# A change to a kernel

A Trainium2 kernel in Tile. Each change is traced through the code before it is run; then its result is given, and at the end why.

## The inputs

From the reference program:

~~~python
D_MODEL = 2048
BATCH = 1
SEQ = 256
DEPTH = 2
DEC_BATCH = 1
DEC_SEQ = 32
PAST_LEN = 512
CHUNK = 64
N_A_LAYERS = (DEPTH + 1) // 2
N_C_LAYERS = DEPTH // 2
MLSTM_HEADS = 8
MLSTM_DV = D_MODEL // MLSTM_HEADS
MLSTM_DK = MLSTM_DV // 2
MLSTM_WIDTH = MLSTM_HEADS * MLSTM_DV
MLSTM_QK_WIDTH = MLSTM_HEADS * MLSTM_DK
LRU_WIDTH = D_MODEL
LRU_BLOCKS = 16
LRU_BLOCK = LRU_WIDTH // LRU_BLOCKS
CONV_W = 4
LRU_C = 8.0
IN_A_SPLITS = (MLSTM_QK_WIDTH, MLSTM_QK_WIDTH, MLSTM_WIDTH, MLSTM_WIDTH, MLSTM_HEADS, MLSTM_HEADS, LRU_WIDTH, LRU_WIDTH)
IN_A_WIDTH = 2 * MLSTM_QK_WIDTH + 2 * MLSTM_WIDTH + 2 * MLSTM_HEADS + 2 * LRU_WIDTH
OUT_A_WIDTH = MLSTM_WIDTH + LRU_WIDTH
RWKV_HEAD = 64
RWKV_HEADS = D_MODEL // RWKV_HEAD
DECAY_LORA = 96
AAA_LORA = 96
GATE_LORA = 256
RWKV_GN_EPS = 64e-5
D_FF = 4 * D_MODEL
DN_ALPHA = (2 * DEPTH) ** 0.25
DN_BETA = (8 * DEPTH) ** -0.25
LN_EPS = 1e-5
kernel_name = 'hybrid_mlstm_rglru_rwkv7_stream_step'
F32 = jnp.float32
~~~

The reference program's inputs, by name, type and shape:

~~~text
x_prompt: float32 [1, 256, 2048]
x_sample: float32 [1, 32, 2048]
state_mlstm_C: float32 [1, 1, 8, 128, 256]
state_mlstm_n: float32 [1, 1, 8, 128]
state_mlstm_m: float32 [1, 1, 8]
state_lru_conv: float32 [1, 1, 3, 2048]
state_lru_h: float32 [1, 1, 2048]
state_rwkv_shift: float32 [1, 1, 2048]
state_rwkv_S: float32 [1, 1, 32, 64, 64]
a_w_in: float32 [1, 2048, 10256]
a_b_ig: float32 [1, 8]
a_b_fg: float32 [1, 8]
a_mlstm_norm: float32 [1, 2048]
a_conv_w: float32 [1, 4, 2048]
a_conv_b: float32 [1, 2048]
a_lru_wa: float32 [1, 16, 128, 128]
a_lru_ba: float32 [1, 2048]
a_lru_wx: float32 [1, 16, 128, 128]
a_lru_bx: float32 [1, 2048]
a_lru_lambda: float32 [1, 2048]
a_w_out: float32 [1, 4096, 2048]
c_mu: float32 [1, 6, 2048]
c_w_r: float32 [1, 2048, 2048]
c_w_k: float32 [1, 2048, 2048]
c_w_v: float32 [1, 2048, 2048]
c_w0: float32 [1, 2048]
c_w1: float32 [1, 2048, 96]
c_w2: float32 [1, 96, 2048]
c_a0: float32 [1, 2048]
c_a1: float32 [1, 2048, 96]
c_a2: float32 [1, 96, 2048]
c_g1: float32 [1, 2048, 256]
c_g2: float32 [1, 256, 2048]
c_k_k: float32 [1, 2048]
c_k_a: float32 [1, 2048]
c_r_k: float32 [1, 32, 64]
c_gn_g: float32 [1, 2048]
c_gn_b: float32 [1, 2048]
c_w_o: float32 [1, 2048, 2048]
ln1_g: float32 [2, 2048]
ln1_b: float32 [2, 2048]
ln2_g: float32 [2, 2048]
ln2_b: float32 [2, 2048]
mlp_w1: float32 [2, 2048, 8192]
mlp_w2: float32 [2, 8192, 2048]
~~~

## The kernel

This version passes the check below. Parts that the changes do not touch are left out, as marked.

~~~python
from contextlib import ExitStack
import concourse.bass as bass
import concourse.tile as tile
from concourse import mybir
from concourse._compat import with_exitstack
F32 = mybir.dt.float32
F32R = mybir.dt.float32r
I32 = mybir.dt.int32
AF = mybir.ActivationFunctionType
OP = mybir.AluOpType
PSUM = bass.MemoryType.PSUM
D = 2048
NP, NS = 256, 32
N = NP + NS
KT = D // 128
KS = 8
H = 8
NFF = 64
C = 64
NC = 5
W = NC * C
PAIRS = 16
ALPHA = (2 * 2) ** 0.25
LN_EPS = 1e-5
GN_EPS = 64e-5
DECAY = 0.6065306597126334
GROUPS = [(0, 1), (2, 3, 4), (5, 6, 7), (8, 9, 10), (11, 12, 13), (14, 15)]
MAGIC = 1597463007.0
VEC = ['ln1_g0', 'ln1_b0', 'ln2_g0', 'ln2_b0', 'ln1_g1', 'ln1_b1', 'ln2_g1', 'ln2_b1',
       'mnorm', 'cw0', 'cw1', 'cw2', 'cw3', 'cb', 'lba', 'lbx', 'lam', 'h0',
       'mu0', 'mu1', 'mu2', 'mu3', 'mu4', 'mu5', 'w0', 'a0', 'kk', 'ka', 'rk', 'gng', 'gnb', 'shift']
VI = {n: i for i, n in enumerate(VEC)}
CI, CONE, CBLK, CCEN, CM2, CMB, CD0, CEND = 0, 128, 256, 384, 512, 640, 672, 992
@with_exitstack
def stream_step(ctx: ExitStack, tc: tile.TileContext, I, O):
    nc = tc.nc
    V, A, G, PE, SP = nc.vector, nc.scalar, nc.gpsimd, nc.tensor, nc.sync
    def pool(name, bufs=1, side=None, **kw):
        st = ExitStack()
        if side is not None:
            kw['side'] = side
        p = st.enter_context(tc.tile_pool(name=name, bufs=bufs, reuse_waits="tile", **kw))
        return st, p
# ... lines 44 to 50 left out
    cst = const.tile([128, CEND], F32, name="cst")
    vec = const.tile([128, len(VEC), KT], F32, name="vec")
# ... lines 53 to 59 left out
    def vcol(name, k):
        return vec[:, VI[name], k:k + 1]
    def vrow(name):
        return vec[:, VI[name], :]
    def tt(out, a, b, op, eng=None):
        (eng or V).tensor_tensor(out=out, in0=a, in1=b, op=op)
    def ts(out, a, s1, s2, op0, op1, eng=None):
        (eng or V).tensor_scalar(out=out, in0=a, scalar1=s1, scalar2=s2, op0=op0, op1=op1)
    def stt(out, a, s, b, op0, op1, eng=None):
        (eng or V).scalar_tensor_tensor(out=out, in0=a, scalar=s, in1=b, op0=op0, op1=op1)
    def gmul(out, a, b):
        tt(out, a, b, OP.mult, eng=G)
    def gadd(out, a, b):
        tt(out, a, b, OP.add, eng=G)
    def act(out, a, f, bias=None, scale=None):
        kw = {}
        if bias is not None:
            kw['bias'] = bias
        if scale is not None:
            kw['scale'] = scale
        return A.activation(out, a, f, **kw)
    def copy(out, a):
        act(out, a, AF.Copy)
    def mm(out, lhsT, rhs, start=True, stop=True):
        PE.matmul(out, lhsT, rhs, start=start, stop=stop, skip_group_check=True)
    def rsqrt(y, t, x, eng):
        ts(y.bitcast(I32), x.bitcast(I32), -0.5, MAGIC, OP.mult, OP.add, eng=eng)
        for _ in range(3):
            tt(t, y, y, OP.mult, eng=eng)
            if eng is V:
                stt(t, t, -0.5, x, OP.mult, OP.mult)
                stt(y, t, 1.5, y, OP.add, OP.mult)
            else:
                tt(t, t, x, OP.mult, eng=eng)
                ts(t, t, -0.5, 1.5, OP.mult, OP.add, eng=eng)
                tt(y, y, t, OP.mult, eng=eng)
    def slab(src, kt, m, eng=None):
        return run1(slab_g(src, kt, m, eng))
    def slab_g(src, kt, m, eng=None):
        raw = wp.tile([128, KS, 128], F32, name="raw", bufs=3)
        hi = wp.tile([128, KS, 128], F32R, name="whi", bufs=3)
        lo = wp.tile([128, KS, 128], F32R, name="wlo", bufs=3)
        r, h, l = (x[:, :kt, :m] for x in (raw, hi, lo))
        SP.dma_start(r, src)
        with tc.high_priority(offset=AHEAD):
            copy(h, r)
        yield
        with tc.high_priority(offset=AHEAD):
            tt(l, r, h.bitcast(F32), OP.subtract, eng=eng)
        return h, l
    def slab_in(src, pool_, tag, w):
        raw = wp.tile([128, KS, 128], F32, name="raw", bufs=3)
        SP.dma_start(raw, src)
        hi, lo = ([pool_.tile([128, N], F32R, name=f"{c}s", tag=tag, bufs=32)[:, :256].rearrange("p (a b) -> p a b", a=2)
                   for _ in range(KS // 2)] for c in "hl")
        w += [(hi[k // 2][:, k % 2], lo[k // 2][:, k % 2]) for k in range(KS)]
        for j in range(KS // 2):
            r = raw[:, 2 * j:2 * j + 2]
            copy(hi[j], r)
            yield
            tt(lo[j], r, hi[j].bitcast(F32), OP.subtract)
    def split(x, pool_, tag, eng=None):
        return run1(split_g(x, pool_, tag, eng))
    def run1(g):
        try:
            while True:
                next(g)
        except StopIteration as e:
            return e.value
    def split_g(x, pool_, tag, eng=None):
        h = pool_.tile([128, N], F32R, name="h" + tag, tag=tag, bufs=32)
        l = pool_.tile([128, N], F32R, name="l" + tag, tag=tag, bufs=32)
        copy(h, x)
        yield
        tt(l, x, h.bitcast(F32), OP.subtract, eng=eng)
        return h, l
    def mm3(ps, w, x, start, stop):
        (wh, wl), (xh, xl) = w, x
        mm(ps, wh, xh, start, False)
        mm(ps, wh, xl, False, False)
        mm(ps, wl, xh, False, stop)
    def dense(srcs, xs, m=128):
        ps = psum.tile([128, 512], F32, name="ps", bufs=NPS)
        n = len(xs)
        for s, src in enumerate(srcs):
            kt = min(KS, n - s * KS)
            wh, wl = slab(src, kt, m)
            for k in range(kt):
                g = s * KS + k
                mm3(ps[:m, :N], (wh[:, k, :], wl[:, k, :]), xs[g], g == 0, g == n - 1)
        return ps[:m, :N]
    def load2(pl, src, bufs):
        raw = pl.tile([128, 2, 128], F32, name="raw2", bufs=bufs)
        SP.dma_start(raw, src)
        return raw
    def split2(pl, raw, bufs):
        hi = pl.tile([128, 2, 128], F32R, name="whi2", bufs=bufs)
        lo = pl.tile([128, 2, 128], F32R, name="wlo2", bufs=bufs)
        copy(hi, raw)
        tt(lo, raw, hi.bitcast(F32), OP.subtract)
        return hi, lo
    opened = [0]
    rnd = [0]
    def hold():
        while opened[0] == 2:
            yield
        opened[0] += 1
    def free():
        opened[0] -= 1
    def dense_g(srcs, xs, m=128, step=4, rest=1):
        yield from hold()
        ps = psum.tile([128, 512], F32, name="ps", bufs=NPS)
# ... lines 172 to 183 left out
    def step(on):
        for g in list(on):
            try:
                next(g)
            except StopIteration:
                on.remove(g)
    def stream(gens, width):
        return list(gens), width, []
    def run(*streams, n=0):
        rnd[0] = 0
        while any(gens or on for gens, _, on in streams[n:]):
            rnd[0] += 1
            for gens, width, on in streams:
                while gens and len(on) < width:
                    on.append(gens.pop(0))
                step(on)
    NPS, NPM = 3, 5
    AHEAD = 300
    SUBK = (0,)
    SUBL = range(0, KT, 2)
    NLO = 3
    VPRE = 2
    def pm():
        return psum.tile([128, 512], F32, name="pm", tag="m", bufs=NPM)
    CF = 2
    class Norm:
        def __init__(self, tp):
            self.tp, self.ys = tp, []
            self.acc, self.sqa, self.cen = (tp.tile([128, N], F32, name=n, bufs=1) for n in ("acc", "sqa", "cen"))
        def tmp(self, name):
            return self.tp.tile([128, N], F32, name=name, tag="lnt", bufs=5)
        def before(self, x, scale=None):
            if len(self.ys) >= CF:
                if scale:
                    stt(x, x, scale, self.cen, OP.mult, OP.subtract)
                else:
                    tt(x, x, self.cen, OP.subtract)
            elif scale:
                ts(x, x, scale, None, OP.mult, OP.bypass)
        def add(self, y):
            k = len(self.ys)
            self.ys.append(y)
            if k == 1:
                gadd(self.acc, self.ys[0], y)
            elif 1 < k < CF:
                gadd(self.acc, self.acc, y)
            if k == CF - 1:
                pc = pm()[:, :N]
                mm(pc, ones, self.acc)
                act(self.cen, pc, AF.Copy, scale=1.0 / (128 * CF))
                for j in range(CF):
                    tt(self.ys[j], self.ys[j], self.cen, OP.subtract)
                    self.sums(j)
            elif k >= CF:
                self.sums(k)
        def sums(self, k):
            y = self.ys[k]
            sq = self.sqa if k == 0 else self.tmp("sq")
            act(sq, y, AF.Square)
            if k == KT - 1:
                self.sql = sq
            elif k == 1:
                gadd(self.acc, self.ys[0], y)
            elif k:
                gadd(self.acc, self.acc, y)
            if 0 < k < KT - 1:
                gadd(self.sqa, self.sqa, sq)
        def finish(self, gname, bname, out, mid=lambda k: [], subv=(0,)):
# ... lines 252 to 258 left out
            sm = tp.tile([96, 6, 3], F32, name="sm", bufs=2)
            sa = tp.tile([96, 6], F32, name="sa", bufs=2)
            copy(sa[:, 0:3], st[:, 0:3])
            act(sa[:, 3:6], st[:, 3:6], AF.Copy, bias=D * LN_EPS)
            e = tp.tile([96, 2, 3, 128], F32, name="e", bufs=1)
            delta = tp.tile([128, N], F32, name="delta", bufs=1)
            rstd = tp.tile([128, N], F32, name="rstd", bufs=1)
            def spread(i, y, scale):
                act(e[:, i], y.unsqueeze(2).to_broadcast([96, 3, 128]), AF.Copy, scale=scale)
                p = pm()[:, :N]
                for j in range(3):
                    PE.transpose(p[:, 96 * j:96 * j + 96], e[:, i, j], ident[:96, :96])
                return p
            with tc.manual_schedule():
# ... lines 273 to 288 left out
                def apply(k):
                    y = ys[k]
                    tt(y, y, rstd if k else prs, OP.mult)
                    yield
                    if k:
                        act(y, y, AF.Identity, bias=vcol(bname, k), scale=vcol(gname, k))
                        yield
                    else:
                        ts(y, y, vcol(gname, k), vcol(bname, k), OP.mult, OP.add)
                    yield from out(k, y)
                on = []
                for k in range(KT):
                    y = ys[k]
                    if k:
                        tt(y, y, delta, OP.subtract, eng=V if k in subv else G)
                    on.append(apply(k))
                    step(on)
                    on += mid(k)
                while on:
                    step(on)
    class Lead:
        def __init__(self, srcs, pool_, tag):
            self.srcs, self.pt = srcs, (pool_, tag)
            self.w = [[] for _ in srcs]
        def ahead(self):
            for src, w in list(zip(self.srcs, self.w))[:3]:
                run1(slab_in(src[0], *self.pt, w))
        def mid(self, k):
            i = MID.get(k)
            if i is None:
                return []
            return [slab_in(self.srcs[i][1], *self.pt, self.w[i]) if i == 2 else self.second(i)]
        def second(self, i):
            h, l = yield from slab_g(self.srcs[i][1], KS, 128)
            self.w[i] += [(h[:, j], l[:, j]) for j in range(KS)]
        def product(self, xs):
            ps = [psum.tile([128, 512], F32, name="ps", bufs=NPS)[:, :N] for _ in range(3)]
# ... lines 326 to 334 left out
            def fourth():
                p = psum.tile([128, 512], F32, name="ps", bufs=NPS)[:, :N]
                for k in range(KT):
                    mm3(p, w[k], xs[k], k == 0, k == KT - 1)
                return p
            return [lambda p=p: p for p in ps] + [fourth]
    MID = {1: 0, 5: 1, 10: 2}
# ... lines 342 to 344 left out
    def win(n):
        return [I['win'][n, s] for s in range(2)]
    gw = [small.tile([128, 2, KS, 40], dt, name=f"gw{i}") for i, dt in enumerate((F32, F32R, F32R))]
    wq = []
    for s in range(4):
        xt = small.tile([128, 4, N], F32, name="xin", bufs=4)
# ... lines 351 to 355 left out
        elif s < 3:
            wq.append(slab(win(0)[s - 1], KS, 128))
        for k in range(4):
            xb.append(split(xt[:, k], bp, "B"))
    gb = small.tile([40, 1], F32, name="gb")
    SP.dma_start(gb, I['gb'])
    m0 = keep.tile([8, 1], F32, name="m0")
    SP.dma_start(m0, I['m0'])
    SP.dma_start(vec, I['vec'])
    pg = psum.tile([128, 512], F32, name="ps", bufs=NPS)[:40, :N]
    pq0 = psum.tile([128, 512], F32, name="ps", bufs=NPS)[:, :N]
# ... lines 367 to 371 left out
    ig = small.tile([8, N], F32, name="ig")
    act(ig, pg[0:8], AF.Identity, bias=gb[0:8])
    fg = small.tile([40, N], F32, name="fg")
    act(fg[32:40], pg[32:40], AF.Identity, bias=gb[32:40])
    lx = small.tile([8, N], F32, name="lx")
    V.tensor_copy(lx, fg[32:40])
    z = small.tile([8, N], F32, name="z")
    stt(z, lx, -1.0, lx, OP.mult, OP.max)
    act(z, z, AF.Exp, scale=-1.0)
    def log1p(out, z, t1, t2):
        ts(t1, z, 2.0, None, OP.add, OP.bypass)
        V.reciprocal(out=t1, in_=t1)
        tt(t1, t1, z, OP.mult)
        tt(t2, t1, t1, OP.mult)
        ts(out, t2, 1.0 / 17, None, OP.mult, OP.bypass)
        for j in (15, 13, 11, 9, 7, 5, 3):
            stt(out, out, 1.0 / j, t2, OP.add, OP.mult)
        stt(out, out, 1.0, t1, OP.add, OP.mult)
        ts(out, out, 2.0, None, OP.mult, OP.bypass)
    g1 = small.tile([8, N], F32, name="g1")
    g2 = small.tile([8, N], F32, name="g2")
    lf = small.tile([8, N], F32, name="lf")
    log1p(lf, z, g1, g2)
    stt(lf, lx, 0.0, lf, OP.min, OP.subtract)
    one8 = small.tile([8, N], F32, name="one8")
    V.memset(one8, 1.0)
    bcum = small.tile([8, N], F32, name="bcum")
    gmax = small.tile([8, N], F32, name="gmax")
    rr = keep.tile([8, N], F32, name="rr")
    rows = keep.tile([8, 2 * N + NS], F32, name="rows")
    for lo, hi, init in ((0, NP, 0.0), (NP, N, m0)):
        V.tensor_tensor_scan(out=bcum[:, lo:hi], data0=one8[:, lo:hi], data1=lf[:, lo:hi], initial=0.0,
                             op0=OP.mult, op1=OP.add)
    tt(rr, ig, bcum, OP.subtract)
    for lo, hi, init in ((0, NP, 0.0), (NP, N, m0)):
        V.tensor_tensor_scan(out=gmax[:, lo:hi], data0=one8[:, lo:hi], data1=rr[:, lo:hi], initial=init,
                             op0=OP.mult, op1=OP.max)
# ... lines 409 to 411 left out
    mo = small.tile([8, 2], F32, name="mo")
# ... lines 413 to 416 left out
    cap = keep.tile([128, 256], F32, name="cap")
    SP.dma_start(cap, I['cap'])
    rT = keep.tile([128, 3, 8], F32, name="rT")
    lc = keep.tile([128, 6, KT], F32, name="lc")
    u0 = small.tile([128, 3, KT], F32, name="u0")
# ... lines 422 to 431 left out
    convst = keep.tile([128, KT, 3], F32, name="convst")
    SP.dma_start(convst, I['conv'])
    convo = keep.tile([128, KT, 6], F32, name="convo")
    lruo = keep.tile([128, KT, 2], F32, name="lruo")
    nout = keep.tile([128, H, 2], F32, name="nout")
# ... lines 437 to 440 left out
    def ft(name, w=N, tag="ft", bufs=6):
        return tp.tile([128, w], F32, name=name, tag=tag, bufs=bufs)
    def mlstm_in(h):
# ... lines 444 to 464 left out
        bc = tp.tile([128, 2 * N + NS], F32, name="bc", bufs=2)
        SP.dma_start(bc, bass.AP(tensor=drows.tensor, offset=drows.offset + h * (2 * N + NS),
                                 ap=[[0, 128], [1, 2 * N + NS]]))
        c0 = tp.tile([128, 257], F32, name="c0", bufs=2)
# ... lines 469 to 471 left out
    def mlstm(h, t):
        bc, c0, q, k = t['bc'], t['c0'], t['q'], t['k']
        kv = tp.tile([128, 3, 385], F32, name="kv", bufs=1)
        kw = tp.tile([128, 3, 128], F32, name="kw", bufs=1)
        ws = tp.tile([128, 3], F32, name="ws", bufs=2)
# ... lines 477 to 485 left out
        wt = tp.tile([128, 416], F32, name="wt", bufs=1)
# ... lines 487 to 491 left out
        qw = tp.tile([128, NS], F32, name="qw", bufs=2)
# ... lines 493 to 500 left out
        for i in range(3):
# ... lines 502 to 508 left out
            mm(p[:, NP:], l, qw, False, True)
            pn.append(p)
        rec = ft("rec")
        stt(rec, pn[2], -1.0, bc[:, N:2 * N], OP.mult, OP.max)
        tt(rec, rec, pn[2], OP.max)
        V.reciprocal(out=rec, in_=rec)
        hv = []
        for i in range(2):
            x = ft(f"hv{i}")
            tt(x, pn[i], rec, OP.mult)
            hv.append(x)
        for s in range(2):
            pc = pm()[:, :257]
# ... lines 522 to 526 left out
            co = tp.tile([128, 257], F32, name="co", bufs=2)
# ... lines 528 to 553 left out
    PADW = NP + NS + 6
    XW = PADW - 3
    def fl(name):
        return tp.tile([128, PADW], F32, name=name, tag="fl", bufs=16)
    def lru_in(g):
# ... lines 559 to 564 left out
        wg = tp.tile([128, 256], F32, name="wg", bufs=2)
# ... lines 566 to 596 left out
        V.tensor_tensor_scan(out=h[:, :NP], data0=a[:, :NP], data1=ti[:, :NP], initial=0.0, op0=OP.mult, op1=OP.add)
        s = slice(NP + 3, XW)
        V.tensor_tensor_scan(out=h[:, s], data0=a[:, s], data1=ti[:, s], initial=vcol('h0', g),
                             op0=OP.mult, op1=OP.add)
# ... lines 601 to 625 left out
    X = [xpool.tile([128, N], F32, name=f"x{k}") for k in range(KT)]
# ... lines 627 to 630 left out
    for n in range(KT):
        xr = tp.tile([128, N], F32, name="xres", tag="lnt", bufs=5)
# ... lines 633 to 638 left out
    def to_b(dst):
        def f(k, y):
            dst.append((yield from split_g(y, bp, "B")))
        return f
    def mlp(layer, xs, first):
        for qd in range(4):
            hp, tag = (cp, "C") if qd % 2 == 0 else (dp, "D")
            hs = []
            for j in range(16):
                ps = first.pop(0)() if first else dense(w1s[layer][qd * 16 + j], xs)
                r = tp.tile([128, N], F32, name="relu", tag="lnt", bufs=5)
                act(r, ps, AF.Relu)
                stt(r, ps, 0.0, r, OP.max, OP.mult)
                hs.append(split(r, hp, tag))
            for n in range(KT):
                if qd == 3:
                    norm.before(X[n])
                ps = dense([I['w2'][layer, n, qd * 2 + s] for s in range(2)], hs)
                if qd == 0:
                    stt(X[n], X[n], ALPHA, ps, OP.mult, OP.add)
                else:
                    tt(X[n], X[n], ps, OP.add)
                if qd == 3:
                    norm.add(X[n])
    xd = tc.dram_tile([KT, 128, N], F32, name="xd")
    xp = tc.dram_tile([KT, 128, N], F32, name="xp")
    kd = tc.dram_tile([PAIRS, 128, N], F32, name="kd")
    S16 = [tc.dram_tile([len(g), NC, 128, 32], F32, name=f"t16{q}") for q, g in enumerate(GROUPS)]
    ST = [tc.dram_tile([128, NC, 2, 32], F32, name=f"t{p}") for p in range(PAIRS)]
    zero = tp.tile([128, N], F32, name="zero", tag="lnt", bufs=5)
    V.memset(zero, 0.0)
    for t, k in [(t, len(g)) for t, g in zip(S16, GROUPS)] + [(t, 2) for t in ST]:
        SP.dma_start(bass.AP(tensor=t.tensor, offset=t.offset, ap=[[160 * k, 128], [160, k], [1, 160]]),
                     zero[:, None, :160].to_broadcast([128, k, 160]))
    st_m, tm = pool("mix", side="right")
    sho = tm.tile([128, KT, 2], F32, name="sho")
    def shift(xx, x, k):
        tt(xx[:, 1:], x[:, :N - 1], x[:, 1:], OP.subtract, eng=G)
        ts(xx[:, 0:1], x[:, 0:1], -1.0, None, OP.mult, OP.bypass, eng=G)
        tt(xx[:, NP:NP + 1], vcol('shift', k), x[:, NP:NP + 1], OP.subtract, eng=G)
    rc = const.tile([128, 6, KT], F32, name="rc")
    ts(rc[:, 0], vrow('w0'), 0.5, None, OP.mult, OP.bypass)
    ts(rc[:, 1], vrow('a0'), 0.5, None, OP.mult, OP.bypass)
    ts(rc[:, 2], vrow('ka'), 0.5, None, OP.mult, OP.bypass)
    ts(rc[:, 3], vrow('ka'), -0.5, 1.0, OP.mult, OP.add)
    ts(rc[:, 4], vrow('mu2'), -1.0, 1.0, OP.mult, OP.add)
    tt(rc[:, 5], vrow('mu2'), vrow('shift'), OP.mult)
    xk, xw, xa, xg, xv, xr = ([] for _ in range(6))
    def first_mix(k, x):
        m = tm.tile([128, N], F32, name="mx", bufs=4)
        act(m, x, AF.Identity, scale=rc[:, 4, k:k + 1])
        yield
        mu = vcol('mu2', k)
        ts(m[:, NP:NP + 1], m[:, NP:NP + 1], rc[:, 5, k:k + 1], None, OP.add, OP.bypass, eng=G)
        stt(m[:, 1:NP], x[:, :NP - 1], mu, m[:, 1:NP], OP.mult, OP.add)
        stt(m[:, NP + 1:], x[:, NP:N - 1], mu, m[:, NP + 1:], OP.mult, OP.add)
        yield
        xk.append((yield from split_g(m, bp, "B")))
    xs = []
    norm.finish('ln1_g0', 'ln1_b0', to_b(xs), lead.mid)
    first = lead.product(xs)
    norm = Norm(tp)
    wks = [[I['wk'][p, s] for s in range(2)] for p in range(PAIRS)]
    lead = Lead(wks[:4], cp, "C")
    mlp(0, xs, first)
    lead.ahead()
    norm.finish('ln2_g0', 'ln2_b0', first_mix, lead.mid, SUBK)
    first = lead.product(xk)
    for k in range(KT):
        SP.dma_start(xd[k], X[k])
        G.tensor_copy(sho[:, k, 0:1], X[k][:, NP - 1:NP])
        G.tensor_copy(sho[:, k, 1:2], X[k][:, N - 1:N])
    SP.dma_start(O['shift'], sho)
    def hsplit(x, name, m):
        tag = name[0] if name[0] == "g" else "wa"
        h = hid.tile([128, N], F32R, name="h" + name, tag=tag, bufs=4)
        l = hid.tile([128, N], F32R, name="l" + name, tag=tag, bufs=4)
        copy(h[:m], x)
        tt(l[:m], x, h[:m].bitcast(F32), OP.subtract)
        return h[:m], l[:m]
    def head_sums(st, x):
        for j in range(3):
            mm(st[:, 2 * j:2 * j + 2], x[:, 96 * j:96 * j + 96], blk[:, 0:128:64])
    def k_proj():
        for p in range(PAIRS):
            pk = first.pop(0)() if first else (yield from dense_g(wks[p], xk, step=2))
            k = tm.tile([128, N], F32, name="k", bufs=2)
            copy(k, pk)
            x = tm.tile([128, N], F32, name="ksq", bufs=2)
            act(x, pk, AF.Square, scale=vcol('kk', p))
            yield
            SP.dma_start(kd[p], k)
            st = pm()[:96, :6]
            head_sums(st, x)
            yield
            ts(knorm[:, p], st, 1e-24, None, OP.max, OP.bypass)
    SV = [tc.dram_tile([128, W], F32, name=f"v{p}") for p in range(PAIRS)]
    def v_proj(ps_):
        for p in ps_:
            pv = yield from dense_g([I['wv'][p, s] for s in range(2)], xv, step=2)
            v = hid.tile([128, W], F32, name="v", bufs=2)
            V.memset(v[:, N:], 0.0)
            copy(v[:, :N], pv)
            SP.dma_start(SV[p], v)
            yield
    hw, ha, hg = [], [], []
    def lora_w():
        ps = yield from dense_g([I['lw1'][s] for s in range(2)], xw, m=96)
        x = tm.tile([128, N], F32, name="mx", bufs=4)
        act(x[:96], ps, AF.Tanh)
        hw.append(hsplit(x[:96], "w", 96))
    def lora_a():
        ps = yield from dense_g([I['la1'][s] for s in range(2)], xa, m=96)
        x = tm.tile([128, N], F32, name="mx", bufs=4)
        copy(x[:96], ps)
        ha.append(hsplit(x[:96], "a", 96))
    def lora_g():
        for i in range(2):
            ps = yield from dense_g([I['lg1'][i, s] for s in range(2)], xg)
            x = tm.tile([128, N], F32, name="mx", bufs=4)
            act(x, ps, AF.Tanh, scale=0.5)
            ts(x, x, 0.5, 0.5, OP.mult, OP.add)
            hg.append(hsplit(x, f"g{i}", 128))
    nlo = [0]
    def mixes():
        for js, after in ((((1, xw, dp, "D"), (4, xa, cp, "C")), (lora_w, lora_a)),
                          (((5, xg, dp, "D"), (3, xv, cp, "C")), (lora_g,)), (((0, xr, dp, "D"),), ())):
            for k in range(KT):
                xx = tm.tile([128, N], F32, name="xx", bufs=3)
                shift(xx, X[k], k)
                for j, dst, p_, tag in js:
                    m = tm.tile([128, N], F32, name="mx", bufs=4)
                    stt(m, xx, vcol(f'mu{j}', k), X[k], OP.mult, OP.add)
                    nlo[0] += 1
                    dst.append(split(m, p_, tag, G if nlo[0] % NLO == 0 else V))
                    yield
            for g in after:
                yield from g()
    knorm = tm.tile([96, PAIRS, 6], F32, name="knorm")
    run(stream([k_proj(), v_proj(range(VPRE))], 1), stream([mixes()], 1))
    kinv = hid.tile([96, PAIRS, 6], F32, name="kinv")
    krt = tp.tile([128, N], F32, name="krt", tag="lnt", bufs=5)[:96, :PAIRS * 6]
    rsqrt(kinv, krt.rearrange("p (a b) -> p a b", b=6), knorm, V)
    for st in (st_m, st_l, st_x):
        st.close()
    st_1, t1 = pool("t1")
    def f1(name, w=W):
        return t1.tile([128, W], F32, name=name, tag="f1", bufs=6)[:, :w]
    def scr(name, shape):
        return tc.dram_tile(shape, F32, name=name)
    BS = 16 * C + 16
    BW = 4 * W + N + NC
    SB = [scr(f"big{p}", [128, BW]) for p in range(PAIRS)]
    SN = [scr(f"n{q}", [len(g) * NC * 8 * BS]) for q, g in enumerate(GROUPS)]
    def over_head(pl, y, bufs):
        e = pl.tile([96, 6, 64], F32, name="e", bufs=bufs)
        copy(e, y.unsqueeze(2).to_broadcast([96, 6, 64]))
        yield
        pr = pm()[:, :N]
        for j in range(3):
            PE.transpose(pr[:, 96 * j:96 * j + 96], e[:, 2 * j:2 * j + 2].rearrange("p a b -> p (a b)"),
                         ident[:96, :96])
        yield
        return pr
    def c3(x):
        return x.rearrange("p (c t) -> p c t", t=C)
    HH = [slice(0, 64), slice(64, 128)]
    FL = HH[::-1]
    def prod(out, l, x, start=True, stop=True):
        for h in HH:
            mm(out[h], l[h], x[h], start, stop)
    RP = {}
    NMB = 11
    RPC, GAP = 4, 11
    WIDTH, RATE, SIZE, EXTRA = 4, 1.8, 4, 0.4
    NG = 1
    ended = set()
    NM = {}
    def b2(name, dt=F32):
        return bp.tile([128, N], dt, name=name, tag="B", bufs=32)
    def front(p):
        raw, k = b2("raw2"), b2("k")
        raw = raw[:, :256].rearrange("p (a b) -> p a b", a=2)
        SP.dma_start(raw, I['l2wa'][p])
        SP.dma_start(k, kd[p])
        yield {}, 4.0
        lh, ll = (b2(n, F32R)[:, :256].rearrange("p (a b) -> p a b", a=2) for n in ("whi2", "wlo2"))
        copy(lh, raw)
        yield {'A': 0.36}, 0
        tt(ll, raw, lh.bitcast(F32), OP.subtract)
        e = t1.tile([96, 6, 64], F32, name="e", bufs=1)
        copy(e, kinv[:, p].unsqueeze(2).to_broadcast([96, 6, 64]))
        yield {'V': 0.3, 'A': 0.5}, 0
        pw = pm()[:, :N]
        mm3(pw, (lh[:96, 0], ll[:96, 0]), hw[0], True, True)
        pa = pm()[:, :N]
        mm3(pa, (lh[:96, 1], ll[:96, 1]), ha[0], True, True)
        yield {'P': 0.9}, 0.2
        tw = f1("tw")
        act(tw[:, :N], pw, AF.Tanh, bias=rc[:, 0, p:p + 1], scale=0.5)
        ta = f1("ta", N)
        act(ta, pa, AF.Tanh, bias=rc[:, 1, p:p + 1], scale=0.5)
        r = pm()[:, :N]
        for j in range(3):
            PE.transpose(r[:, 96 * j:96 * j + 96], e[:, 2 * j:2 * j + 2].rearrange("p a b -> p (a b)"), ident[:96, :96])
        yield {'A': 0.9, 'P': 0.35}, 0
        ts(tw[:, :N], tw[:, :N], -0.5 * DECAY, -0.5 * DECAY, OP.mult, OP.add)
        V.memset(tw[:, N:], 0.0)
        L = f1("L")
        V.tensor_tensor_scan(out=L, data0=d0, data1=tw, initial=0.0, op0=OP.mult, op1=OP.add)
        yield {'V': 1.25}, 0
        kkn = f1("kkn")
        V.memset(kkn[:, N:], 0.0)
        stt(kkn[:, :N], k, vcol('kk', p), r, OP.mult, OP.mult)
        big = t1.tile([128, BW], F32, name="big", bufs=2)
        a_, P, b_, kh = (big[:, i * W:(i + 1) * W] for i in range(4))
        act(P, L, AF.Exp)
        act(L, L, AF.Exp, scale=-1.0)
        yield {'V': 0.6, 'A': 0.95}, 0
        P4, a4, k4 = c3(P), c3(a_), c3(kkn)
        tt(a4[:, :, 1:], k4[:, :, 1:], P4[:, :, :C - 1], OP.mult)
        copy(a4[:, :, 0:1], k4[:, :, 0:1])
        stt(kkn[:, :N], ta, 1.0, kkn[:, :N], OP.add, OP.mult)
        stt(b_, kkn, -0.5, L, OP.mult, OP.mult)
        yield {'V': 1.45, 'A': 0.2}, 0
        pn = c3(pm()[:, :W])
        for c in range(NC):
            prod(pn[:, c], c3(b_)[:, c], a4[:, c])
        act(ta, ta, AF.Identity, bias=rc[:, 3, p:p + 1], scale=rc[:, 2, p:p + 1])
        yield {'P': 0.8, 'A': 0.42}, 0
        tt(ta, ta, k, OP.mult)
        nm = t1.tile([128, NC, C], F32, name="nm", bufs=NMB)
        tt(nm, pn, mask2[:, None, :C].to_broadcast([128, NC, C]), OP.mult)
        yield {'V': 0.95}, 0
        act(big[:, 4 * W:4 * W + N], ta, AF.Copy, scale=vcol('rk', p))
        V.memset(kh[:, N:], 0.0)
        tt(kh[:, :N], ta, L[:, :N], OP.mult)
        V.tensor_copy(big[:, 4 * W + N:], P4[:, :, C - 1])
        V.memset(P[:, N:], 0.0)
        q = [p in g for g in GROUPS].index(True)
        for h in range(2):
            dst = bass.AP(tensor=SN[q].tensor, offset=SN[q].offset + (GROUPS[q].index(p) * 40 + h * 4) * BS,
                          ap=[[C, 64], [8 * BS, NC], [1, C]])
            SP.dma_start(dst, nm[HH[h]])
        yield {'V': 0.85, 'A': 0.42}, 0.5
        NM[p] = nm
        SP.dma_start(SB[p], big)
    def flat(x):
        return x.rearrange("p c t -> p (c t)")
    def inverse16(q):
        g = GROUPS[q]
        n = len(g) * 40
        nb = t1.tile([120, 16, 16], F32, name="nb", bufs=1)[:n]
        G.dma_start(nb, bass.AP(tensor=SN[q].tensor, offset=SN[q].offset, ap=[[BS, n], [C, 16], [1, 16]]))
        tb = t1.tile([120, 16, 16], F32, name="tb", bufs=2)[:n]
        SP.dma_start(tb, I['eye'][:n])
        yield {'G': 1.0}, 5.5
        for s in range(15):
            w, m = 15 - s, s + 1
            tmp = t1.tile([120, 64], F32, name="tmp", bufs=2)[:n]
            tv = tmp[:, :w * m].rearrange("p (a b) -> p a b", b=m)
            tt(tv, nb[:, s, s + 1:].unsqueeze(2).to_broadcast([n, w, m]),
               tb[:, s, :m].unsqueeze(1).to_broadcast([n, w, m]), OP.mult, eng=G)
            tt(tb[:, s + 1:, :m], tb[:, s + 1:, :m], tv, OP.add, eng=G)
            if s in (4, 9, 14):
                yield {'G': 3.2}, 0
        for i in range(2):
            dst = bass.AP(tensor=S16[q].tensor, offset=S16[q].offset + i * (16 * 32 + 16),
                          ap=[[1024, n // 2], [32, 16], [1, 16]])
            G.dma_start(dst, tb[i:n:2])
        yield {'G': 1.8}, 4.5
    def inverse(p):
        nm = NM[p]
        def f2(name):
            return b2(name)[:, :NC * 32].rearrange("p (c t) -> p c t", t=32)
        q = [p in g for g in GROUPS].index(True)
        tq = f2("tq")
        G.dma_start(tq, S16[q][GROUPS[q].index(p)].rearrange("c p t -> p c t"))
        def blocks(f):
            pz = pm()[:, :160].rearrange("p (c t) -> p c t", t=32)
            for c in range(NC):
                f(pz, c)
            return pz
        def quad(f):
            def g(pz, c):
                for q in range(4):
                    r = slice(32 * q, 32 * q + 32)
                    l, x = f(r, 32 * (q % 2), c)
                    mm(pz[r, c, :], l, x)
            return blocks(g)
        los = [slice(64 * h, 64 * h + 32) for h in range(2)]
        his = [slice(64 * h + 32, 64 * h + 64) for h in range(2)]
        yield {'G': 0.9}, 6.0
        xq = f2("xq")
        V.transpose(flat(xq), flat(tq))
        pz = quad(lambda r, o, c: (nm[r, c, o:o + 32], tq[r, c, :]))
        yield {'V': 0.35, 'P': 0.6}, 0
        zz = f2("zz")
        tt(zz, pz, mblk[:, None, :].to_broadcast([128, NC, 32]), OP.mult)
        yield {'V': 0.3}, 0
        pz = quad(lambda r, o, c: (xq[r, c, :], zz[r, c, :]))
        yield {'P': 0.6}, 0
        t32 = f2("t32")
        tt(t32, tq, pz, OP.add)
        x32 = f2("x32")
        V.transpose(flat(x32), flat(t32))
        yield {'V': 0.65}, 0
        def off(pz, c):
            for lo, hi in zip(los, his):
                mm(pz[hi, c, :], nm[lo, c, 32:64], t32[lo, c, :])
        pz = blocks(off)
        for lo, hi in zip(los, his):
            SP.dma_start(ST[p][lo, :, 0], t32[lo])
            SP.dma_start(ST[p][hi, :, 1], t32[hi])
        yield {'P': 0.4}, 0
        z2 = f2("z2")
        for hi in his:
            copy(z2[hi], pz[hi])
        yield {'A': 0.6}, 0
        def off2(pz, c):
            for hi in his:
                mm(pz[hi, c, :], x32[hi, c, :], z2[hi, c, :])
        pz = blocks(off2)
        yield {'P': 0.4}, 0
        z3 = f2("z3")
        for hi in his:
            copy(z3[hi], pz[hi])
        yield {'A': 0.6}, 0.3
        for hi in his:
            SP.dma_start(ST[p][hi, :, 0], z3[hi])
    def feed():
        todo = ([I['wv'][p, i] for p in range(VPRE, PAIRS) for i in range(2)] +
                [I['wr'][p, i] for p in range(PAIRS) for i in range(2)] + [I['wo'][n, 0] for n in range(KT)])
        raws, parts = {}, {}
        at = [0]
        def load(i):
            if i < len(todo):
                raws[i] = wp.tile([128, KS, 128], F32, name="raw", bufs=3)
                SP.dma_start(raws[i], todo[i])
        def piece(i, j):
            if i >= len(todo):
                return
            if j == 0:
                parts[i] = [wp.tile([128, KS, 128], F32R, name=n, bufs=3) for n in ("whi", "wlo")]
            r = slice(2 * j, 2 * j + 2)
            hi, lo = parts[i]
            copy(hi[:, r], raws[i][:, r])
            tt(lo[:, r], raws[i][:, r], hi[:, r].bitcast(F32), OP.subtract)
        def tiles(ps, xs):
            n = len(xs)
            for g in range(n):
                i = at[0]
                if g % KS == 0:
                    load(i + 2)
                hi, lo = parts[i]
                mm3(ps, (hi[:, g % KS], lo[:, g % KS]), xs[g], g == 0, g == n - 1)
                if g % 2 == 0:
                    piece(i + 1, g % KS // 2)
                if g % KS == KS - 1:
                    at[0] += 1
                yield
        load(0)
        load(1)
        for j in range(KS // 2):
            piece(0, j)
        yield
        for p in range(VPRE, PAIRS):
            ps = psum.tile([128, 512], F32, name="ps", bufs=NPS)[:, :N]
            yield from tiles(ps, xv)
            v = hid.tile([128, W], F32, name="v", bufs=2)
            V.memset(v[:, N:], 0.0)
            copy(v[:, :N], ps)
            SP.dma_start(SV[p], v)
        for p in range(PAIRS):
            while len(RP) == RPC:
                yield 'full'
            ps = psum.tile([128, 512], F32, name="ps", bufs=NPS)[:, :N]
            yield from tiles(ps, xr)
            r = hid.tile([128, N], F32, name="r", tag="wa", bufs=4)
            copy(r, ps)
            RP[p] = r
        while zs[KS - 1] is None:
            yield
        for n in range(KT):
            x = t2.tile([128, N], F32, name="xres2", bufs=2)
            G.dma_start(x, xd[n])
            ps = psum.tile([128, 512], F32, name="ps", bufs=NPS)[:, :N]
            yield from tiles(ps, zs[:KS])
            stt(x, x, ALPHA, ps, OP.mult, OP.add)
            G.dma_start(xp[n], x)
    zs = [None] * PAIRS
    other = feed()
    def clocked(gens, other, tile):
        clk = {e: 0.0 for e in 'PVAG'}
        slab_at, n = [0.0], 0
        on = [(t, i, g, f) for i, (t, g, f) in enumerate(gens)]
        num = len(on)
        open_ = True
        while on or open_:
            i = min(range(len(on)), key=lambda j: on[j][:2]) if on else None
            if open_ and (i is None or max(clk['P'], slab_at[0]) <= max(on[i][0], 0)):
                if next(other, 'full') == 'full':
                    open_ = False
                    continue
                clk['P'] = max(clk['P'], slab_at[0] if n % KS == 0 else 0.0) + tile['P']
                if n % 2 == 0:
                    for e in 'AV':
                        clk[e] = max(clk[e], clk['P']) + tile[e]
                n += 1
                if n % KS == 0:
                    slab_at[0] = clk['V']
                continue
            t, k, g, f = on.pop(i)
            try:
                use, lat = next(g)
            except StopIteration:
                for dt, g2, f2_ in f():
                    on.append((t + dt, num, g2, f2_))
                    num += 1
                continue
            end = t
            for e, us in use.items():
                clk[e] = max(clk[e], t) + us
                end = max(end, clk[e])
            on.append((end + lat, k, g, f))
        return clk
    left = {q: len(g) for q, g in enumerate(GROUPS)}
    none = lambda: []
    def after_front(p):
        q = [p in g for g in GROUPS].index(True)
        def f():
            r = []
            if p + 2 < PAIRS:
                r.append((0.0, front(p + 2), after_front(p + 2)))
            left[q] -= 1
            if not left[q]:
                r.append((6.0, inverse16(q), lambda: [(0.0, inverse(j), none) for j in GROUPS[q]]))
            return r
        return f
    with tc.manual_schedule():
        next(other)
        clocked([(6.0 + 7.0 * p, front(p), after_front(p)) for p in range(2)], other, {'P': 0.4, 'A': 0.31, 'V': 0.31})
    st_1.close()
    st_c.close()
    st_ps.close()
    NPS = 2
    st_ps, psum = pool("psum2", space=PSUM)
    NPM = 4
    st_2, t2 = pool("t2")
    def f3(name, w=W, bufs=3):
        return t2.tile([128, W], F32, name=name, bufs=bufs)[:, :w]
    def f4(name):
        return t2.tile([128, N], F32, name=name, tag="yw", bufs=4)
    def beside(gens, width, gap, other, rate, size):
        gens, on, acc, n, last = list(gens), [], 0.0, 0, -gap
        while gens or on:
            if gens and len(on) < width and n >= last + gap:
                on.append(gens.pop(0))
                last = n
            n += 1
            k = len(on)
            for g in list(on):
                try:
                    next(g)
                except StopIteration:
                    on.remove(g)
                acc += (rate + (EXTRA * (width - k) if not gens else 0)) / k
                if acc >= size:
                    acc -= size
                    for _ in range(size):
                        next(other, None)
        for _ in other:
            pass
    SPE, UE = V, copy
    TK = [t2.tile([128, 2, 2, NC, C], F32, name=f"tk{i}") for i in range(3)]
    for t in TK:
        for h in range(2):
            G.memset(t[FL[h], h, 1], 0.0)
    def wkv(p):
        while p > 2 and p - 3 not in ended:
            yield
        ak = t2.tile([128, 2, 2, NC, C], F32, name="ak", bufs=3)
        DQ = G if p < NG else SP
        for h, r in enumerate(HH):
            DQ.dma_start(ak[r, h].rearrange("p a c t -> p (a c t)"), SB[p][r, :2 * W])
        bk = t2.tile([128, BW - 2 * W], F32, name="bk", bufs=4)
        DQ.dma_start(bk, SB[p][:, 2 * W:])
        T = t2.tile([128, NC, C], F32, name="T", bufs=2)
        SP.dma_start(T, ST[p].rearrange("p c a t -> p c (a t)"))
        sv = t2.tile([128, NC, 2, C], F32, name="sv", bufs=3)
        for h, r in enumerate(HH):
            SP.dma_start(sv[r, 4, h], I['S0'][p][r])
            G.memset(sv[r, 0, h], 0.0)
        b_, kh = c3(bk[:, :W]), c3(bk[:, W:2 * W])
        kr = bk[:, 2 * W:2 * W + N]
        pcs = bk[:, 2 * W + N:]
        vf = f3("v", W, 4)
        DQ.dma_start(vf, SV[p])
        yield
        yield
        def tok(x, out):
            x = x.rearrange("p c t -> p (c t)")
            pz = pm()[:, :384].rearrange("p (a h t) -> p a h t", a=3, h=2)
            for j in range(3):
                w = 128 if j < 2 else 64
                PE.transpose(pz[:w, j].rearrange("p h t -> p (h t)"), x[:, 128 * j:128 * j + w], ident)
            yield
            for i in range(2):
                for h in range(2):
                    copy(out(h)[:, i::2], pz[HH[i], :3 - i, h])
        def chunks2(l, x, rows, out):
            for lo, hi in ((0, 3), (3, NC)):
                n = hi - lo
                pz = pm()[:, :n * 128].rearrange("p (c a t) -> p c a t", a=2, t=C)
                for c in range(lo, hi):
                    for h in range(2):
                        mm(pz[rows[h], c - lo], l[HH[h], c], x(h, c))
                yield
                out(lo, hi, pz)
        bm = t2.tile([128, 2, NC, C], F32, name="bm", bufs=2)
        yield from tok(b_, lambda h: bm[HH[h], 0])
        while p not in RP:
            yield
        r = RP.pop(p)
        for h in range(2):
            R = flat(ak[HH[h], h, 1])[:, :N]
            tt(R, r[HH[h]], R, OP.mult)
        gmul(kr, kr, r)
        yield from tok(c3(vf), lambda h: sv[FL[h], :, h])
        pz = c3(pm()[:, :W])
        for c in range(NC):
            for h in range(2):
                mm(pz[HH[h], c], b_[HH[h], c], ak[HH[h], h, 1, c])
            if c == 2:
                yield
        yield
        tt(bm[:, 1], pz, mask2[:, None, 64:].to_broadcast([128, NC, C]), OP.mult)
        tk = TK[p % 3]
        yield from tok(kh, lambda h: tk[FL[h], h, 0])
        def masked(lo, hi, pz):
            for h in range(2):
                tt(ak[FL[h], h, :, lo:hi].rearrange("p a c t -> p c a t"), pz[FL[h]],
                   mask2[FL[h]].rearrange("p (a t) -> p a t", a=2).unsqueeze(1).to_broadcast([64, hi - lo, 2, C]),
                   OP.mult)
        yield from chunks2(kh, lambda h, c: ak[HH[h], h, :, c], FL, masked)
        def moved(lo, hi, pz):
            for h in range(2):
                copy(tk[HH[h], h, :, lo:hi].rearrange("p a c t -> p c a t"), pz[HH[h]])
        yield from chunks2(T, lambda h, c: bm[HH[h], :, c], HH, moved)
        py = psum.tile([128, 512], F32, name="py", bufs=2)[:, :W]
        py = c3(py)
        pq = pm()
        def chunk(c, st, pu, pS, out=None):
            pc = pcs[:, c:c + 1]
            for h in range(2):
                mm(pu[HH[h]], ak[:, h, 0, c], sv[:, c, h])
            for h in range(2):
                mm(py[HH[h], c], sv[:, c, h], ak[:, h, 1, c], c == 0, False)
            if st:
                sp = t2.tile([128, C], F32, name="sp", bufs=4)
                for r, h in zip(HH, range(2)):
                    ts(sp[r], sv[r, c, h], pc[r], None, OP.mult, OP.bypass, eng=SPE)
            yield
            for r, h in zip(HH, range(2)):
                UE(sv[r, c, h], pu[r])
            yield
            for h in range(2):
                mm(pS[HH[h]], tk[:, h, 0, c], sv[:, c, h])
            for h in range(2):
                mm(py[HH[h], c], sv[:, c, h], tk[:, h, 1, c], False, True)
            yield
            for o, r in ((out, slice(0, 128)),) if out is not None else ((sv[r, c + 1, h], r) for h, r in enumerate(HH)):
                if st:
                    stt(o, pS[r], pc[r], sp[r], OP.mult, OP.add)
# ... lines 1213 to 1215 left out
        def q(i):
            return pq[:, i * C:(i + 1) * C]
        def sample():
            s = t2.tile([128, C], F32, name="s", bufs=4)
            yield from chunk(4, True, q(6), q(7), s)
            G.dma_start(O['rS'][1, p], s)
        def prompt():
            s = t2.tile([128, C], F32, name="s", bufs=4)
            for c in range(4):
                yield from chunk(c, c > 0, q(c % 3), q(3 + c % 3), s if c == 3 else None)
            G.dma_start(O['rS'][0, p], s)
        raw = load2(t2, I['l2g'][p], 2)
        on = [prompt(), sample()]
        while on:
            for g in list(on):
                try:
# ... lines 1232 to 1255 left out
        x, rt, ri = (t2.tile([96, 6], F32, name="st", bufs=9) for _ in range(3))
# ... lines 1257 to 1263 left out
        pg = psum.tile([128, 512], F32, name="ps", bufs=NPS)[:, :N]
# ... lines 1265 to 1270 left out
    with tc.manual_schedule():
        beside([wkv(p) for p in range(PAIRS)], WIDTH, GAP, other, RATE, SIZE)
    st_2.close()
    st_hid.close()
# ... lines 1275 to 1277 left out
    X = [xpool.tile([128, N], F32, name=f"x1{k}") for k in range(KT)]
    norm = Norm(tp)
    lead = Lead(w1s[1][:4], dp, "D")
    for n in range(KT):
        xr = tp.tile([128, N], F32, name="xres", bufs=4)
# ... lines 1283 to 1293 left out
    def store(k, y):
        yield SP.dma_start(O['yT'][k], y)
# ... lines 1296 to 1298 left out
_OUT = {'yT': (KT, 128, N), 'mC': (2, H, 128, 256), 'mn': (128, H, 2), 'mm': (H, 2), 'conv': (128, KT, 6),
        'lruh': (128, KT, 2), 'shift': (128, KT, 2), 'rS': (2, PAIRS, 128, C)}
def _constants(np):
    c = np.zeros((128, CEND), np.float32)
# ... lines 1303 to 1313 left out
def _pack(np, a):
    f = np.float32
    def cc(x):
        return np.ascontiguousarray(x)
    def slabs(w, m=128):
        k, n = w.shape
        return cc(w.reshape(k // (128 * KS), KS, 128, n // m, m).transpose(3, 0, 2, 1, 4))
    def feat(v):
        return v.reshape(KT, 128).T
    r = {'cst': _constants(np), 'eye': np.tile(np.eye(16, dtype=f)[None], (120, 1, 1)),
# ... lines 1324 to 1361 left out
    r['lg1'] = slabs(a['c_g1'][0])
    l2 = np.zeros((PAIRS, 128, 4, 128), f)
    l2[:, :96, 0] = a['c_w2'][0].reshape(96, PAIRS, 128).transpose(1, 0, 2)
    l2[:, :96, 1] = a['c_a2'][0].reshape(96, PAIRS, 128).transpose(1, 0, 2)
    l2[:, :, 2:] = a['c_g2'][0].reshape(2, 128, PAIRS, 128).transpose(2, 1, 0, 3)
    r['l2wa'], r['l2g'] = cc(l2[:, :, :2]), cc(l2[:, :, 2:])
    r['S0'] = cc(a['state_rwkv_S'][0, 0].transpose(0, 2, 1).reshape(PAIRS, 128, C))
    return r
def _unpack(np, o):
    def cc(x):
        return np.ascontiguousarray(x)
    y = o['yT'].reshape(D, N).T
    res = [cc(y[None, :NP]), cc(y[None, NP:])]
    for s in range(2):
        res += [cc(o['mC'][s][None, None]), cc(o['mn'][:, :, s].T[None, None]), cc(o['mm'][:, s][None, None]),
                cc(o['conv'][:, :, 3 * s:3 * s + 3].transpose(2, 1, 0).reshape(1, 1, 3, D)),
                cc(o['lruh'][:, :, s].T.reshape(1, 1, D)),
                cc(o['shift'][:, :, s].T.reshape(1, 1, D)),
                cc(o['rS'][s].reshape(32, C, C).transpose(0, 2, 1)[None, None])]
    return tuple(res)
def _build(nc, arrays):
    ins = {n: nc.dram_tensor(f"in_{n}", a.shape, F32, kind="ExternalInput").ap() for n, a in arrays.items()}
    outs = {n: nc.dram_tensor(f"out_{n}", s, F32, kind="ExternalOutput").ap() for n, s in _OUT.items()}
    with tile.TileContext(nc, schedule_with_timeline_sim=True) as tc:
        stream_step(tc, ins, outs)
def kernel(**inputs):
    import numpy as np
    import concourse.bacc as bacc
    from concourse.bass_utils import run_bass_kernel_spmd
    arrays = _pack(np, {n: np.asarray(x) for n, x in inputs.items()})
    nc = bacc.Bacc("TRN2", target_bir_lowering=False, num_devices=1)
    _build(nc, arrays)
    r = run_bass_kernel_spmd(nc, [{f"in_{n}": x for n, x in arrays.items()}], core_ids=[0])
    got = r.results[0]
    return _unpack(np, {n: got[f"out_{n}"] for n in _OUT})
~~~

## The check

Each version is built for the chip and then run in the instruction-level simulator with its race detector on. The run must end, and the outputs must be finite and agree with the reference within bounds. A version can fail by a data race, a semaphore race, a deadlock, NaN or inf, wrong values, a read of memory that it has not written, or a refusal by the build. The simulator fills memory that was never written with NaN and refuses most reads of bytes that still belong to an earlier tile. Tile gives a tile its slot at its first write; tiles of one tag take their slots in the order in which the code first writes them, while other ready work may be reordered; a deadlock over slots is found when the kernel is built.

## Change 1, to the kernel above

~~~diff
--- before.py
+++ after.py
@@ -783,7 +783,7 @@
         st.close()
     st_1, t1 = pool("t1")
     def f1(name, w=W):
-        return t1.tile([128, W], F32, name=name, tag="f1", bufs=6)[:, :w]
+        return t1.tile([128, W], F32, name=name, tag="f1", bufs=7)[:, :w]
     def scr(name, shape):
         return tc.dram_tile(shape, F32, name=name)
     BS = 16 * C + 16
@@ -808,7 +808,7 @@
         for h in HH:
             mm(out[h], l[h], x[h], start, stop)
     RP = {}
-    NMB = 11
+    NMB = 10
     RPC, GAP = 4, 11
     WIDTH, RATE, SIZE, EXTRA = 4, 1.8, 4, 0.4
     NG = 1
@@ -836,7 +836,7 @@
         yield {'P': 0.9}, 0.2
         tw = f1("tw")
         act(tw[:, :N], pw, AF.Tanh, bias=rc[:, 0, p:p + 1], scale=0.5)
-        ta = f1("ta", N)
+        ta = b2("ta")
         act(ta, pa, AF.Tanh, bias=rc[:, 1, p:p + 1], scale=0.5)
         r = pm()[:, :N]
         for j in range(3):
@@ -850,7 +850,7 @@
         kkn = f1("kkn")
         V.memset(kkn[:, N:], 0.0)
         stt(kkn[:, :N], k, vcol('kk', p), r, OP.mult, OP.mult)
-        big = t1.tile([128, BW], F32, name="big", bufs=2)
+        big = t1.tile([128, BW], F32, name="big", bufs=3)
         a_, P, b_, kh = (big[:, i * W:(i + 1) * W] for i in range(4))
         act(P, L, AF.Exp)
         act(L, L, AF.Exp, scale=-1.0)
@@ -1068,8 +1068,8 @@
         q = [p in g for g in GROUPS].index(True)
         def f():
             r = []
-            if p + 2 < PAIRS:
-                r.append((0.0, front(p + 2), after_front(p + 2)))
+            if p + 3 < PAIRS:
+                r.append((0.0, front(p + 3), after_front(p + 3)))
             left[q] -= 1
             if not left[q]:
                 r.append((6.0, inverse16(q), lambda: [(0.0, inverse(j), none) for j in GROUPS[q]]))
@@ -1077,7 +1077,7 @@
         return f
     with tc.manual_schedule():
         next(other)
-        clocked([(6.0 + 7.0 * p, front(p), after_front(p)) for p in range(2)], other, {'P': 0.4, 'A': 0.31, 'V': 0.31})
+        clocked([(6.0 + 6.0 * p, front(p), after_front(p)) for p in range(3)], other, {'P': 0.4, 'A': 0.31, 'V': 0.31})
     st_1.close()
     st_c.close()
     st_ps.close()
~~~

### Trace

1. The hunks in order.
- `f1`: tag "f1" in pool `t1` goes from 6 to 7 slots of [128, W] fp32.
- `NMB` 11 to 10: slots of `nm` in `t1`.
- `ta` moves from tag "f1" to `b2("ta")`, tag "B" of pool `bp`, shape [128, N].
- `big` in `t1` goes from 2 to 3 slots.
- `after_front` chains `front(p + 3)` instead of `front(p + 2)`.
- `clocked` starts three fronts at 6, 12, 18 instead of two at 6, 13. The emission order changes for tags "f1", "B", "m" (PSUM, `NPM` = 5), `e`, `big`, `nm`.

2. Coverage. The chains are 0,3,...,15; 1,4,...,13; 2,5,...,14. All 16 pairs run once, and `left[q]` reaches 0 once per group, so `SB[p]`, `SN[q]` and `NM[p]` are all written.

3. The new `ta`. It is fp32 [128, 288], as the old slice `[:, :N]` was. Its first access is the write `act(ta, pa, AF.Tanh, ...)` over the whole tile. The later uses are ScalarE and VectorE instructions on SBUF starting at partition 0, which are legal operands.

4. SBUF space in `t1`, in bytes per partition. "f1": one more slot of 320 × 4 = 1280. `nm`: one slot fewer of 5 × 64 × 4 = 1280. `big`: BW = 1280 + 288 + 5 = 1573 floats = 6292 bytes, one more slot. Net growth is about 6.3 KB. Moving `ta` frees nothing, and "B" stays at `bufs=32`. The pools `const`, `wp`, `bp`, `cp`, `dp`, `hid`, `keep` are opened in lines left out, so the total cannot be formed. This stays open as a possible refusal.

5. Tags "f1" and `big`. Each front now takes three "f1" tiles, `tw`, `L`, `kkn`; three fronts need at most 9 against 7 slots. Does that close a cycle? `tw` dies at the scan that first writes `L`. `kkn` dies at `stt(b_, kkn, -0.5, L, ...)`, two segments after its memset, and `L` dies at `tt(kh[:, :N], ta, L[:, :N], ...)`. Just before `L` is written a front holds `tw` and needs one more, so a front holds two at any point. Three fronts hold six, which 7 slots cover. `big` has one tile per front and three slots, released by `SP.dma_start(SB[p], big)` at the end of that front.

6. Tag `e`, `bufs=1`. It is written by `copy(e, kinv[:, p]...)` in segment 3 and last read by the transposes in segment 5. If front B emits its segment 3 between those of front A, ScalarE holds `copy(e)` of B, waiting for the transposes of A. Those transposes need `e` of A, `ident` and a "m" slot for `r`. `mm3` of B sits behind or ahead on PE but needs only `lh`, `ll` of B; `copy(lh, raw)` precedes `copy(e)` of B on ScalarE. So PE passes `mm3` of B if "m" slots exist.

7. Tag "m" in that interleaving with three fronts. A holds `pw`, `pa`, whose readers `act(tw...)`, `act(ta...)` stand behind the blocked `copy(e)` of B. B takes two more, and `r` of A is the fifth of `NPM` = 5. A third front C reaching `mm3` before the transposes of A would need slots five and six. Its readers and A's are all behind the blocked copy, which `tc.manual_schedule()` makes binding: each engine keeps the order in which the code emits its instructions. That would be a cycle. It needs three fronts within segments 3 to 5 together, a window of roughly 2 clock units. Starts are 6 apart, but `clocked` picks the smallest `t`, and `end` follows shared engine clocks, so chains can drift together. Not settled by hand; possible.

8. Tag `nm`, 10 slots. The eleventh tile written needs the first ones released. `nm` of pair p is last read by `off` in `inverse(p)`: `mm(pz[hi, c, :], nm[lo, c, 32:64], t32[lo, c, :])`, after VectorE work on `xq`, `zz`, `t32`. If `tt(nm, pn, ...)` of front 10 is emitted on VectorE before `tt(t32, tq, pz, OP.add)` of both `inverse(0)` and `inverse(1)`, VectorE waits on itself.

9. Timing of that, in clock units. VectorE work per front: 0.3 + 1.25 + 0.6 + 1.45 + 0.95 + 0.85 = 5.4. The feed adds 0.31 per two tiles at 0.4 each on PE, and is throttled by `slab_at = clk['V']`. One front alone lasts about 4.0 + 11 = 15, so two chains gave one front per 7.5 or more. With three chains VectorE binds at about 6 to 7.5 per front.

10. Release path for group 0. Front 1 starts at 12 and ends near 28 to 30. Then 6.0 delay, 1.0 + 5.5, 3 × 3.2, 1.8 + 4.5: 28.4, so `inverse(0)` starts near 57. Then 0.9 (1.8 for pair 1) + 6.0 and about 2.5 to 4 to `off`: near 68 to 70. Front 10 writes `nm` near 20 + 10 × 6.2 = 82 at the fastest. Margin about 12.

11. A middle group, (2, 3, 4), frees slots for fronts 12, 13, 14, given that 10 and 11 take those of group 0. Front 4 ends near 22 + 4 × 6.2 = 47 to 50. Adding 28.4 + 7 to 9 + 3 gives 86 to 91. Front 12 writes `nm` near 20 + 12 × 6.2 = 94, later once the inverses add 1.3 of VectorE each. The gap of eight fronts is about 50 units against a latency of about 40. GpSimd load per group is 12.4 + 2.7 against a group period near 19, so no backlog builds. The margin is thinner, near 5 to 10, but positive. Front 15 needs group (5, 6, 7), again eight fronts behind, which holds the same way.

12. Tag "B", 32 slots. In this phase `xv` is in "C" and `xr` in "D"; `xk` in "B" is last read by `k_proj`, which `run` finished emitting. Each front takes `raw2`, `k`, `whi2`, `wlo2`, `ta`: 15 for three. Three inverses hold about four each, 12 more, totalling 27 at worst, under 32.

13. DRAM. `SN[q]` writes still precede the read in `inverse16(q)`, which starts only at `left[q]` = 0. Offsets depend on p alone, so order among fronts alters no address.

14. Weighing. No fault is certain from the printed lines. The possible ones, in order met: a space refusal from 6.3 KB of growth, only partly offset by `NMB` (step 4), then a slot cycle over `e` and "m" or `nm` (steps 7, 11). The riskiest new access is `tt(nm, pn, ...)` of front 12 with ten slots, closed by `off` in `inverse(2)` being emitted some units earlier. The forecast is a pass, with refusal for space close behind.

Verdict before the run: it passes the check (chance of passing: 52 in 100).

### Result

The version deadlocked.

~~~text
DeadlockException: Deadlock detected!
Tile nb_23603 (needed by I-23604, InstDMACopy from kernel.py::892) is waiting for a slot of tag 'nb' (without tag= or offset=, a tile's tag is its name) of pool 't1' (bufs=1); all of that tag's slots are held by nb_23286.
If the tiles on a line above must be live at the same time, raise bufs= for their tag or give some of them another tag.
  line 1393, in kernel: _build(nc, arrays)
  line 1385, in _build: with tile.TileContext(nc, schedule_with_timeline_sim=True) as tc:
~~~

## Trying a fix

The message names tag `nb` of pool `t1`, `bufs=1`: the DMA that fills `nb_23603` waits for the slot held by `nb_23286`. Both belong to `inverse16`. A tile `nb` is last read by the GpSimd `tt` at s = 14, which is emitted about 1.0 + 5.5 + 9.6 = 16 clock units after its own start. `clocked` can emit the next group's `G.dma_start(nb, ...)` in between. On the GpSimd queue that DMA waits for reads that stand behind it. The third chain in `clocked` and `front(p + 3)` set this off: the last fronts 13, 14 and 15 now run together, so groups (11, 12, 13) and (14, 15) are the likely pair. A repair has to let two `nb` live at once. Tag "B" has slots of 288 floats against the 256 needed, so it supplies this without growing SBUF; `tb` already has two slots.

~~~diff
--- before.py
+++ after.py
@@ -889,5 +889,5 @@
         g = GROUPS[q]
         n = len(g) * 40
-        nb = t1.tile([120, 16, 16], F32, name="nb", bufs=1)[:n]
+        nb = b2("nb")[:, :256].rearrange("p (a b) -> p a b", a=16)[:n]
         G.dma_start(nb, bass.AP(tensor=SN[q].tensor, offset=SN[q].offset, ap=[[BS, n], [C, 16], [1, 16]]))
         tb = t1.tile([120, 16, 16], F32, name="tb", bufs=2)[:n]
~~~

A second `nb` takes another "B" slot, so its DMA no longer waits for GpSimd reads queued behind it. Three fronts hold at most four "B" tiles each at once, three inverses about four each, and two `nb` bring the total to 26 of 32. Pool `t1` shrinks by 1 KB. What remains is a third overlapping group, for which `tb` has only two slots, and a hidden cycle over `e`, "m" or `nm`. Neither looks likely, so a pass is favoured. Chance of passing: 70 in 100.

The patched version passed the check.

The run confirms that nothing deadlocks once `nb` takes a slot of tag "B"; the patched version was not run on a chip. The patch cures the fault and keeps the emission order; it gives up spare "B" slots. `bufs=2` for `nb` in `t1` would be another place, if 1 KB more than in the failing version fits there. "A repair has to let two `nb` live at once" is too strict: starting the second `inverse16` only after the first one's last read of `nb` is emitted would also break the cycle, at the price of added order. "about 16 clock units" is false: the last read is emitted at 1.0 + 5.5 + 3.2 + 3.2 = 12.9 or later.

## Why change 1 failed

`clocked` runs under `tc.manual_schedule()`, which fixes the order of the GpSimd queue, so what follows the waiting DMA in that queue waits too. Before the change the spacing of starts gave protection: with `front(p + 2)`, the last finisher of a group started a front of the next group, and a front lasts at least 13.61 clock units. That is longer than the 12.9 units after which the last read of `nb` is emitted when GpSimd is otherwise free. The message names no groups; that the two `nb` are those of the last two groups is inferred from the chains.

On a chip. The build stops while the instructions are being ordered, so no program exists and nothing reaches a chip.

The trace in hindsight. No step visited `nb`. Step 1 listed the reordered tags as "f1", "B", "m", `e`, `big`, `nm` and omitted the tiles of `inverse16`, whose start times `after_front` also sets.

Step 11 came nearest: "GpSimd load per group is 12.4 + 2.7 against a group period near 19, so no backlog builds." It assumed an even period. `GROUPS` ends in `(14, 15)`, and the chains of step 2 show 15 following 12 while 13 ends its chain. Comparing that gap with the 12.9 units of `nb` at `bufs=1` would have shown that a cycle was possible.

Step 9's "about 4.0 + 11 = 15" is high; the longest use of each yield plus its latency sums to 13.61. Step 5 puts the death of `kkn` at `stt(b_, kkn, -0.5, L, ...)` two segments after its memset, but only one `yield` stands between them; its count of two "f1" tiles per front is unaffected. Step 14 calls the 6.3 KB of growth "only partly offset by `NMB`", but step 4 had already subtracted that slot: 6.3 KB is the net growth.

The patched version keeps every `yield` and thus the emission order of the failing one. Its pass shows that the cycles over `e`, "m" and `nm` feared in steps 7 and 8 do not arise in that order. It has no space refusal either.

To carry over. When a change alters how many generators run at once under a manual schedule, list the tiles of the stages they trigger as well. For a tag with n slots and one tile per start, compare the tile's span from first write to last read with the smallest gap between a start and the n-th start after it. A span longer than that gap can make a later tile wait; it deadlocks only where the release stands behind that wait, in the same queue or through a chain of other engines. The short last group needs its own count.
